# A change to a kernel

A Trainium2 kernel in Tile for eight cores. Each change is traced through the code before it is run; then its result is given, and at the end why.

## The inputs

From the reference program:

~~~python
D_MODEL = 1024
BATCH = 1
SEQ = 1024
DEPTH = 1
D_MIX = D_MODEL
D_FOX = D_MIX // 2
D_RET = D_MIX - D_FOX
FOX_HEADS = 8
FOX_HEAD_DIM = D_FOX // FOX_HEADS
RET_HEADS = 4
RET_HEAD_DIM = D_RET // RET_HEADS
D_FF = 2816
BLOCK_Q = 128
RET_CHUNK = 128
ROPE_BASE = 10000.0
LN_EPS = 1e-5
N_MOD = 9
DEEPNORM_ALPHA = (2.0 * DEPTH) ** 0.25
DEEPNORM_BETA = (8.0 * DEPTH) ** -0.25
FFN_RES_WEIGHT = 0.5
SPLITS = [D_FOX, 2 * D_FOX, 3 * D_FOX, 3 * D_FOX + FOX_HEADS,
          3 * D_FOX + FOX_HEADS + D_RET, 3 * D_FOX + FOX_HEADS + 2 * D_RET,
          3 * D_FOX + FOX_HEADS + 3 * D_RET]
D_IN_PROJ = 3 * D_FOX + FOX_HEADS + 4 * D_RET
kernel_name = "fox_retnet_hymba_macaron_deepnorm_adaln"
_first_inputs = setup_float32
_narrow_inputs = setup_float32
~~~

The reference program's inputs, by name, type and shape, before any split over the cores:

~~~text
x: bfloat16 [1, 1024, 1024]
c: bfloat16 [1, 1024]
w_ada: bfloat16 [1, 1024, 9216]
b_ada: bfloat16 [1, 9216]
ffn1_w_gate: bfloat16 [1, 1024, 2816]
ffn1_w_up: bfloat16 [1, 1024, 2816]
ffn1_w_down: bfloat16 [1, 2816, 1024]
ln1_g: bfloat16 [1, 1024]
ln1_b: bfloat16 [1, 1024]
w_in: bfloat16 [1, 1024, 3592]
fox_b_f: bfloat16 [1, 8]
ret_gn_g: bfloat16 [1, 512]
ret_gn_b: bfloat16 [1, 512]
w_o: bfloat16 [1, 1024, 1024]
ln2_g: bfloat16 [1, 1024]
ln2_b: bfloat16 [1, 1024]
ffn2_w_gate: bfloat16 [1, 1024, 2816]
ffn2_w_up: bfloat16 [1, 1024, 2816]
ffn2_w_down: bfloat16 [1, 2816, 1024]
ln3_g: bfloat16 [1, 1024]
ln3_b: bfloat16 [1, 1024]
~~~

## The kernel

This version passes the check below. Parts that the changes do not touch are left out, as marked.

~~~python
from contextlib import ExitStack
from itertools import islice
import numpy as np
import ml_dtypes
from concourse import bass, mybir
from concourse.libnrt import (
    PhysicalAddress,
    get_dma_mask_from_physical,
    logical_to_physical_core_id,
)
BF = mybir.dt.bfloat16
F32 = mybir.dt.float32
# ... lines 13 to 16 left out
D = 1024
P = 128
KT = 8
FF = 1408
MT = 11
# ... lines 22 to 25 left out
FCH = [(0, 256), (256, 384), (640, 384), (1024, 384)]
# ... lines 27 to 34 left out
def input_shard_spec():
    ax = ("core_a", "core_b", "hbm")
    return {
        "c": (None, ax),
        "w_ada": (None, ax, None),
# ... lines 40 to 96 left out
def phys_of_rank(arm, rank):
    base = arm.logical - arm.logical % 8
    return logical_to_physical_core_id(base + rank, arm.node_id_4, trn_type="TRN2")
# ... lines 100 to 114 left out
def pair_send(tc, cc, out, in_, sem):
    for arm in tc.SwitchCoreId([POOL], n=128):
# ... lines 117 to 119 left out
        cc.remote_dma_fused(
            [
                bass.RemoteDMATransfer(
                    dma_engine_mask=mask,
                    src=in_,
                    dst=bass.Dst(out, rid=p.rid, pnc=p.pnc, write_sem=sem.sem),
# ... lines 126 to 128 left out
def group_send(tc, cc, in_, sem, ranks_of, slot_of, per):
    for arm in tc.SwitchCoreId([POOL], n=256):
# ... lines 131 to 134 left out
        for r in members:
            pa = PhysicalAddress.from_phys(phys_of_rank(arm, r))
            tr.append(
                bass.RemoteDMATransfer(
                    dma_engine_mask=engines_for(arm, rank, members, r, per),
                    src=in_,
                    dst=bass.Dst(out, rid=pa.rid, pnc=pa.pnc, write_sem=sem.sem),
# ... lines 142 to 144 left out
def kernel(tc, ins, outs):
# ... lines 146 to 148 left out
    g = pid // 2
    hp = pid % 2
    cst_d = nc.inline_tensor(const_table(), name="cst_tab")
    step_d = nc.inline_tensor(step_table(), name="step_tab")
    tab_d = nc.inline_tensor(core_table(), name="core_tab")
    def after(later, earlier):
        tc.add_manual_dep(
            later.ins,
            earlier.ins.name,
            mybir.DependencyInfo(mybir.DependencyClass.Sync, mybir.DependencyReason.DATA),
            reason="paced load",
        )
    with ExitStack() as es:
        sb = es.enter_context(tc.sbuf_pool(name="sb", bufs=1))
        wp = es.enter_context(tc.sbuf_pool(name="wp", bufs=1))
# ... lines 164 to 171 stand in the diff
            pe_last[0] = nc.tensor.matmul(*a, **k)
        def turn_pe(*a, **k):
            pe_last[0] = nc.tensor.transpose(*a, **k)
        zero = sb.tile([P, 512], BF, name="zero", tag="mix")
# ... lines 176 to 182 stand in the diff
                nc.tensor.matmul(o, still[0][:, 0:P], still[0], start=True, stop=True)
        def recv_after(inst):
            if not ordered[0]:
                after(inst, pe_last[0])
        rm = [rp.tile([P, 8, n], F32, name=f"rm{n}") for n in (16, 24, 32)]
        rpr = [[rp.tile([P, D], BF, name=f"rpr{s}{b}") for b in range(2)] for s in range(2)]
        rpr.append(rpr[0])
        rpk = [rp.tile([P, 4, PKW], BF, name=f"rpk{b}") for b in range(2)]
        rst = [rp.tile([P, 4, 256], BF, name=f"rst{b}") for b in range(2)]
        finall = rp.tile([P, 8, D], BF, name="finall")
        adab = finall[:].rearrange("p a b -> p (a b)")
        shared = [t[:] for t in rm] + [t[:] for r in rpr[:2] for t in r] + [t[:] for t in rpk + rst] + [finall[:]]
        cc = es.enter_context(
            tc.collective(replica_groups=[list(range(8))], shared_outs=shared, sems=24)
# ... lines 197 to 199 left out
        def sem():
            return sems.pop(0)
        paced = []
        hold = [None]
        def wload(out_, in_, lag=2):
            i = nc.sync.dma_start(out=out_, in_=in_)
            if hold[0] is not None:
                after(i, hold[0])
                hold[0] = None
            elif len(paced) >= lag:
                after(i, paced[-lag])
            paced.append(i)
            return i
# ... lines 213 to 216 left out
        nc.sync.dma_start(out=cin[:], in_=ins["c"][0, :].unsqueeze(1))
        ada = sb.tile([P, 2048], BF, name="ada", tag="ff")
        nc.sync.dma_start(out=ada[:], in_=ins["w_ada"][0, :, 0:2048])
# ... lines 220 to 225 left out
        nc.scalar.dma_start(out=vrow[:], in_=ins["b_ada"][0, :].rearrange("(a b) -> a b", b=P))
        lrow = sb.tile([32, P], BF, name="lrow")
        xr = [sb.tile([P, D], BF, name=f"xr{b}", tag=f"xa{b}") for b in range(2)]
        row = [g * 128, (7 - g) * 128]
        for b in range(2):
            nc.sync.dma_start(out=xr[b][:], in_=ins["x"][0, bass.ds(row[b], 128), :])
# ... lines 232 to 237 left out
        def small_loads():
            for j, n in enumerate(("ln1_g", "ln1_b", "ln2_g", "ln2_b")):
                nc.sync.dma_start(
                    out=lrow[8 * j : 8 * j + 8, :], in_=ins[n][0, :].rearrange("(a b) -> a b", b=P)
                )
            nc.sync.dma_start(out=tab[:], in_=tab_d[bass.ds(pid, 1), :, :].squeeze(0))
            nc.sync.dma_start(
                out=step[:].rearrange("p a b -> p (a b)"),
                in_=step_d[bass.ds(pid, 1), :].squeeze(0).partition_broadcast(P),
            )
            nc.sync.dma_start(out=gnb[:, 0, :], in_=ins["ret_gn_g"][0, :].partition_broadcast(P))
            nc.sync.dma_start(out=gnb[:, 1, :], in_=ins["ret_gn_b"][0, :].partition_broadcast(P))
            nc.sync.dma_start(out=bfc[:], in_=ins["fox_b_f"][0, bass.ds(hp * 4, 4)].partition_broadcast(P))
        still_late = cst[:, 0:388]
        def gu_tile(i):
            return wp.tile([P, 2, KT, FCH[i][1]], BF, name=f"gu{i}", tag=f"gu{i}")
        def load_gu(tag, t, i, parts=(0, 1)):
            c0, cs = FCH[i]
            for j in parts:
                n = ("gate", "up")[j]
                src = ins[f"{tag}_w_{n}"][0, :, c0 : c0 + cs].rearrange("(k p) c -> p k c", p=P)
                wload(t[:, j, :, :], src)
        def lk(gu, j, k, m):
            c = m * P
            for (c0, cs), w in zip(FCH, [gu[i] for i in range(4)]):
                if c0 <= c < c0 + cs:
                    return w[:, j, k, c - c0 : c - c0 + P]
        def load_dn(tag, n):
            d = wp.tile([P, MT, 512], BF, name=f"dw{n}", tag=f"dw{n}")
            src = ins[f"{tag}_w_down"][0, :, n * 512 : n * 512 + 512].rearrange("(m p) c -> p m c", p=P)
            for m0, m1 in ((0, 6), (6, 11)):
                wload(d[:, m0:m1, :], src[:, m0:m1, :])
            return d
        brow = {}
        def load_brow(q):
            for n in ("g", "b"):
                t = sb.tile([P, D], BF, name=f"br{q}{n}", tag=f"br{q % 2}{n}")
                wload(t[:], ins[f"ln{q}_{n}"][0, :].partition_broadcast(P))
                brow[q, n] = t
        gu1 = [gu_tile(i) for i in range(4)]
        load_gu("ffn1", gu1[0], 0, parts=(0,))
# ... lines 279 to 281 left out
        def ada_mm(q, src):
            n = c0s[q + 1] - c0s[q]
            p = mm("p_ada_mm")
            for j in range(n):
                mmul(p[:, j : j + 1], src[:, j * P : (j + 1) * P], cact[:], start=True, stop=True)
            t = sb.tile([P, n], F32, name=f"adap{q}")
            cp = nc.vector.tensor_copy(t[:], p[:, 0:n])
            s = sem()
            group_send(tc, cc, t[:], s, lambda r: list(range(8)), lambda r: rm[q][:, r, :], 2)
            cc.wait_inc(s, 16, acquire=[rm[q][:]])
            return cp
        def ada_sum(q):
            c0, c1 = c0s[q], c0s[q + 1]
            recv_after(
                nc.vector.tensor_reduce(mod[:, c0:c1], rm[q][:].rearrange("p r f -> p f r"), axis=AX.X, op=ALU.add)
            )
            nc.vector.tensor_tensor(mod[:, c0:c1], mod[:, c0:c1], vcol[:, c0:c1], ALU.add)
            if q:
                nc.vector.tensor_copy(modb[:, c0:c1], mod[:, c0:c1])
# ... lines 301 to 303 left out
        def gate_rows(q, c0, scale):
            t = sb.tile([P, D], BF, name=f"gb{q}", tag=f"gb{q % 2}")
            for n in range(2):
                p = mm("p_gate_rows")
                for k in range(4):
                    col = c0 + n * 4 + k
# ... lines 310 to 319 left out
            a = sb.tile([P, 8], F32, name=f"lnA{q}")
            b = sb.tile([P, 8], F32, name=f"lnB{q}")
            s_ = sb.tile([P, 8], F32, name=f"lnS{q}")
            nc.vector.tensor_scalar(s_[:], mod[:, sc : sc + 8], 1.0, None, ALU.add)
            nc.vector.tensor_tensor(a[:], s_[:], vcol[:, lg : lg + 8], ALU.mult)
            nc.vector.tensor_tensor(b[:], s_[:], vcol[:, lg + 8 : lg + 16], ALU.mult)
            nc.vector.tensor_tensor(b[:], b[:], mod[:, sh : sh + 8], ALU.add)
            AB[q] = (a, b)
        spin(8)
        cp0 = ada_mm(0, ada)
        hold[0] = cp0
        load_gu("ffn1", gu1[0], 0, parts=(1,))
        for i in range(1, 4):
            load_gu("ffn1", gu1[i], i)
# ... lines 334 to 341 stand in the diff
            for k in range(KT):
                turn_pe(p[:, k, :], xr[b][:, k * P : (k + 1) * P], ident)
            (nc.vector.tensor_copy if b == 0 else nc.scalar.copy)(xT[:, :, b * P : (b + 1) * P], p[:])
        vp = mm("p_vrow", BF, [P, 1024])
        turn_pe(vp[:, 0:72], vrow[:], ident[0:72, 0:72])
        spin(7)
        nc.scalar.copy(vcol[:, 0:72], vp[:, 0:72])
        ada_sum(0)
        sc1 = sb.tile([P, 8], F32, name="sc1")
        nc.vector.tensor_scalar(sc1[:], mod[:, 8:16], 1.0, None, ALU.add)
        hT1 = sb.tile([P, KT, 256], BF, name="hT1", tag="hh")
        for k in range(KT):
            if k % 4 != 3:
                nc.vector.tensor_scalar(
                    hT1[:, k, :], xT[:, k, :], sc1[:, k : k + 1], mod[:, k : k + 1], ALU.mult, ALU.add
                )
            else:
                nc.scalar.activation(
                    hT1[:, k, :], xT[:, k, :], ACTF.Identity, bias=mod[:, k : k + 1], scale=sc1[:, k : k + 1]
                )
        diag = sb.tile([P, 10, P], BF, name="diag")
        nc.gpsimd.memset(adab[:, 7168:8192], 0.0)
        for c in range(10):
            nc.gpsimd.tensor_scalar(diag[:, c, :], ident, tab[:, 268 + c : 269 + c], None, ALU.mult)
        lfx = []
        for b in range(2):
            t = sb.tile([P, 2, 4, 32], BF, name=f"lfx{b}")
            nc.gpsimd.memset(t[:], 0.0)
            lfx.append(t)
        ff1 = sb.tile([P, MT, 256], BF, name="ff1", tag="ff")
        for m in range(9):
            p = mm("p_ln_cols")
            for j in range(2):
                for k in range(KT):
# ... lines 376 to 382 stand in the diff
            p = mm("p_gate_up")
            for i in range(nm):
                for j in range(2):
                    for k in range(KT):
                        mmul(
                            p[:, (j * nm + i) * P : (j * nm + i + 1) * P],
                            lk(gu, j, k, m0 + i),
                            hT[:, k, b * P : (b + 1) * P],
                            start=k == 0,
# ... lines 392 to 400 stand in the diff
                nc.scalar.activation(t[:, 0:w], p[:, 0:w], ACTF.Silu)
            nc.vector.tensor_tensor(
                ff[:, m0 : m0 + nm, b * P : (b + 1) * P],
                t[:, 0:w].rearrange("p (a b) -> p a b", a=nm),
                p[:, w : 2 * w].rearrange("p (a b) -> p a b", a=nm),
                ALU.mult,
            )
        gate_up(gu1, hT1, ff1, 0, 9, 2, False)
        ada_mm(1, adab[:, 0:3072])
        wi = ins["w_in"][0, :, :].rearrange("(k p) c -> p k c", p=P)
        WIN = (
            (((1024, 256), (1536, 4)), 260),
            (((0, 256), (512, 256)), 512),
# ... lines 414 to 427 stand in the diff
                for g_ in list(gens):
                    if next(g_, gens) is gens:
                        gens.remove(g_)
        mhalf = sb.tile([P, 2], F32, name="mhalf")
        nc.gpsimd.memset(mhalf[:], -0.5)
        mark = sb.tile([P, 1], F32, name="mark")
        def marker():
            return nc.gpsimd.memset(mark[:], 0.0)
# ... lines 436 to 454 stand in the diff
                pair_send(tc, cc, self.rv[:, sl], self.s[:, sl], sm)
                cc.wait_inc(sm, 16, acquire=[self.rv[:, sl]])
            def part(self, n, nmm, lhs, rhs):
                self.mm(n, nmm, lhs, rhs)
                self.send(n)
            def resid_add(self, n, eng):
                sl = slice(n * 512, (n + 1) * 512)
                eng.tensor_tensor(self.y[:, sl], self.resid[:, sl], self.s[:, sl], ALU.add)
                self.own.append(n)
            def half_norm(self, n):
                sl = slice(n * 512, (n + 1) * 512)
                if n not in self.own:
                    self.resid_add(n, nc.vector)
                recv_after(nc.vector.tensor_tensor(self.y[:, sl], self.y[:, sl], self.rv[:, sl], ALU.add))
                self.halves.append(n)
                return nc.vector.bn_stats(self.st[:, n, :], self.y[:, sl])
            def norm(self, cols=None):
                weave(self.norm_steps(cols))
                return self.z
            def norm_steps(self, cols=None):
                y, st = self.y, self.st
# ... lines 476 to 489 stand in the diff
                    nc.vector.tensor_scalar(z[:], y[:], ag[:, 0:1], r[:], ALU.subtract, ALU.mult)
                else:
                    nc.vector.scalar_tensor_tensor(
                        z[:], y[:, cols], ag[:, 0:1], brow[3, "g"][:, cols], ALU.subtract, ALU.mult
                    )
                    yield
                    nc.vector.scalar_tensor_tensor(z[:], z[:], r[:], brow[3, "b"][:, cols], ALU.mult, ALU.add)
                yield
        def next_h(q, b, z, hT):
            A, B = AB[q]
            dv, ac = (0, 1, 2, 3), (4, 5, 6, 7)
            pp = {}
            for ks in (dv, ac):
                p = mm("p_next_h", BF, [P, KT, P])
                for k in ks:
                    turn_pe(p[:, k, :], z[:, k * P : (k + 1) * P], ident)
                pp[ks] = p
            for k in dv:
                nc.vector.tensor_scalar(
                    hT[:, k, b * P : (b + 1) * P], pp[dv][:, k, :], A[:, k : k + 1], B[:, k : k + 1], ALU.mult, ALU.add
                )
            for k in ac:
                nc.scalar.activation(
                    hT[:, k, b * P : (b + 1) * P], pp[ac][:, k, :], ACTF.Identity, bias=B[:, k : k + 1], scale=A[:, k : k + 1]
                )
        def affine(dst, z, q, eng=None):
            e = eng or nc.vector
            i = e.tensor_tensor(dst, z[:], brow[q, "g"][:], ALU.mult)
            recv_after(i)
            e.tensor_tensor(dst, dst, brow[q, "b"][:], ALU.add)
            return i
# ... lines 521 to 528 stand in the diff
            ada_sum(1)
            gate_rows(0, 16, 0.5 / ALPHA)
            ln_cols(0, 24, 32, 72)
            R[0].send(0)
        down1(0, 0, False)
        lvp = mm("p_lrow", BF, [P, 1024])
        turn_pe(lvp[:, 0:32], lrow[:], ident[0:32, 0:32])
        nc.scalar.copy(vcol[:, 72:104], lvp[:, 0:32])
# ... lines 537 to 550 stand in the diff
            qT.append(sb.tile([P, 4, P], BF, name=f"qT{b}"))
            rqT.append(sb.tile([P, 2, 2, P], BF, name=f"rqkT{b}"))
            rv.append(sb.tile([P, 256], BF, name=f"rv{b}"))
            rgx.append(sb.tile([P, 256], BF, name=f"rgx{b}"))
            sgs.append(sb.tile([P, 2, 256], BF, name=f"sg{b}"))
        def heads(t, h0):
            return t[:, 0:512].rearrange("p (h k) -> p h k", h=4)[:, h0:4:2, :]
        def vaug(t):
            return t[:, 512:772].rearrange("p (h d) -> p h d", h=4)
        for b in range(2):
            nc.gpsimd.memset(vaug(pk[b])[:, :, 64:65], 1.0)
            for o, h0 in ((96, 0), (32, 1)):
                r = slice(o, o + 32)
                nc.gpsimd.tensor_copy(heads(pk[b], h0)[r], tab[r, 280 + b : 281 + b].unsqueeze(1).to_broadcast([32, 2, P]))
            for o, h0 in ((64, 0), (0, 1)):
                r = slice(o, o + 32)
                nc.gpsimd.tensor_copy(
                    qT[b][r, h0:4:2, :], cst[r, 384 + h0 : 388 : 2].unsqueeze(2).to_broadcast([32, 2, P])
                )
        qrs = [None, None]
        quad = lambda r: [2 * q + r % 2 for q in range(4)]
        def hs(b, k):
            return hT2[:, k, b * P : (b + 1) * P]
        nlfs = [None, None]
        def ip1(b):
# ... lines 576 to 584 stand in the diff
        def ip1b(b):
            nlf = nlfs[b]
            lp = pk[b][:, 772:780].rearrange("p (s h) -> p s h", s=2)
            nc.vector.tensor_copy(lp[:, 0, :], nlf[:])
            nc.vector.tensor_tensor(lp[:, 1, :], nlf[:], lp[:, 0, :], ALU.subtract)
            for a, h0 in ((2, 0), (0, 1)):
                nc.vector.tensor_copy(
                    lfx[b][:, :, a, 0:4].rearrange("p s (h d) -> p s h d", h=2),
                    lp[:, :, h0:4:2].unsqueeze(3).to_broadcast([P, 2, 2, 2]),
                )
        def ip2(b):
            p2 = mm("p_ip2")
            for j in (2, 3, 0, 1):
                for k in range(KT):
                    mmul(
                        p2[:, j * P : (j + 1) * P], wqk[:, k, j * P : (j + 1) * P], hs(b, k), start=k == 0, stop=k == KT - 1
                    )
            for o, h0 in ((0, 0), (64, 1)):
                r = slice(o, o + 64)
                nc.scalar.copy(heads(pk[b], h0)[r], p2[r, 256:512].rearrange("p (a b) -> p a b", a=2))
            for o, h0 in ((0, 0), (64, 1)):
                r = slice(o, o + 64)
                nc.scalar.mul(qT[b][r, h0:4:2, :], p2[r, 0:256].rearrange("p (a b) -> p a b", a=2), HD**-0.5)
            if b == 1:
                nc.scalar.activation(warm[:], nlfs[1][:, 0:1], ACTF.Exp)
        def ip2b(b, between=None):
            pkb = pk[b]
            pn = mm("p_ip2b")
            for s in range(2):
# ... lines 614 to 620 stand in the diff
            for o, h0 in ((64, 0), (0, 1)):
                r = slice(o, o + 32)
                nc.vector.scalar_tensor_tensor(
                    heads(pkb, h0)[r],
                    hi[r, :].unsqueeze(1).to_broadcast([32, 2, P]),
                    tab[r, 282:283],
                    pn[r, 0:128].unsqueeze(1).to_broadcast([32, 2, P]),
                    ALU.mult,
                    ALU.add,
                )
            sm = sem()
            group_send(
                tc, cc, pkb[:], sm, quad,
                (lambda r: rpk[0][:, r // 2, :]) if b == 0 else (lambda r: rpk[1][:, 3 - r // 2, :]),
                4,
            )
            cc.wait_inc(sm, 16, acquire=[rpk[b][:]])
# ... lines 638 to 653 stand in the diff
                    qk[:, 2 + hh, :], p3[:, 256 + hh * P : 384 + hh * P], tab[:, 256 + 2 * b + hh : 257 + 2 * b + hh]
# ... lines 655 to 661 stand in the diff
                (nc.gpsimd, "rtp", t2, t1, ALU.add, qr[:, :, 64:128]),
# ... lines 663 to 670 stand in the diff
            qrs[b] = qr
        def ip4(b, part=None):
            p4 = halves("ip4", b, wrv, part)
            if part == 0:
                return
            nc.scalar.copy(rv[b][:], p4[:, 0:256])
            nc.scalar.copy(rgx[b][:], p4[:, 256:512])
        def ip5(b):
            qr = qrs[b]
            pst = mm("p_ip5")
            for hh in range(2):
                mmul(
                    pst[:, hh * P : (hh + 1) * P], qr[:, 2 + hh, :], rv[b][:, hh * P : (hh + 1) * P], start=True, stop=True
                )
            pt = mm("p_ip5", BF, [P, 4, P])
            for j in range(4):
                turn_pe(pt[:, j, :], qr[:, j, :], ident)
            stt = sb.tile([P, 256], BF, name=f"st{b}", tag="stt")
            nc.scalar.copy(stt[:], pst[:, 0:256])
            sm = sem()
            group_send(
                tc, cc, stt[:], sm, quad,
                (lambda r: rst[0][:, r // 2, :]) if b == 0 else (lambda r: rst[1][:, 3 - r // 2, :]),
                4,
            )
            cc.wait_inc(sm, 16, acquire=[rst[b][:]])
# ... lines 697 to 707 stand in the diff
                nc.gpsimd.tensor_tensor(t[:], t[:], rgx[b][:], ALU.mult)
                nc.gpsimd.tensor_tensor(sg[:], t[:], rgx[b][:], ALU.add)
            nc.gpsimd.tensor_tensor(sgs[b][:, 0, :], sg[:], gnb[:, 0, :], ALU.mult)
            nc.gpsimd.tensor_tensor(sgs[b][:, 1, :], sg[:], gnb[:, 1, :], ALU.mult)
        mixs, mixT = {}, {}
        slots = [[(0, c) for c in range(3)], [(0, c) for c in range(4)] + [(1, c) for c in range(3)]]
        runs = [[(0, 3, 0)], [(0, 4, 0), (4, 3, 1)]]
        class Att:
            def __init__(self, b):
                self.b = b
                self.ns = len(slots[b])
                self.sp, self.nm, self.pe, self.pT = {}, {}, {}, {}
# ... lines 720 to 726 stand in the diff
                        for o in (32, 96):
                            mmul(
                                pt[o : o + 32, 0:4],
                                step[:, 3 * b + j, :],
                                rpk[t][:, s_, 772 + 4 * s : 776 + 4 * s],
# ... lines 732 to 740 stand in the diff
                    recv_after(
# ... lines 742 to 747 stand in the diff
                for r, _ in parts:
                    nc.vector.scalar_tensor_tensor(bm[r], bh[r], tab[r, 283:284], bo[r], ALU.mult, ALU.add)
                yield
                for r, h0 in parts:
                    nc.vector.tensor_copy(qT[b][r, h0:4:2, :], bm[r, h0:4:2].unsqueeze(2).to_broadcast([32, 2, P]))
            def score(self, h):
# ... lines 754 to 760 stand in the diff
                mmul(o, qT[b][kr, h, :], pk[b][kr, hb], start=False, stop=False)
                mmul(o, qT[b][nr, h, :], pk[b][nr, hb], start=False, stop=True)
                for s0, n, t in runs[b]:
                    mmul(sp[:, s0 : s0 + n, :], qT[b][:, h, :], rpk[t][:, 0:n, hb], start=True, stop=True)
# ... lines 765 to 784 stand in the diff
                cp(pT[:, 0 : ns + 1, :], ptp[:, 0 : ns + 1, :])
                self.pT[h] = pT
# ... lines 787 to 793 stand in the diff
                        if c == ns
                        else rpk[slots[b][c][0]][:, slots[b][c][1], 512 + h * 65 : 577 + h * 65]
                    )
                    mmul(
                        self.po[:, h * 65 : (h + 1) * 65], self.pT[h][:, c, :], v, start=c == 0, stop=c == ns
# ... lines 799 to 805 stand in the diff
                    mixs[b][:, 0:256].rearrange("p (h d) -> p h d", h=4),
                    po[:, :, 0:64],
                    den[:].unsqueeze(2).to_broadcast([P, 4, 64]),
                    ALU.mult,
                )
        sTs, states = [None, None], [None, None]
        def ret_state(b, between=None):
            sl = slots[b]
            psS = mm("p_ret_state")
            for c, (t, s_) in enumerate(sl):
                mmul(
                    psS[:, 0:256], diag[:, 3 * b + c, :], rst[t][:, s_, :], start=c == 0, stop=c == len(sl) - 1
                )
            psT = mm("p_ret_state")
            for hh in range(2):
                mmul(
                    psT[:, hh * P : (hh + 1) * P], rqT[b][:, 1, hh, :], rqT[b][:, 0, hh, :], start=True, stop=True
# ... lines 823 to 831 stand in the diff
            sTs[b], states[b] = sT, state
        pros = {}
        def ret_out(b):
            sT, state = sTs[b], states[b]
            pro = mm("p_ret_out")
            for hh in range(2):
                o = pro[:, hh * P : (hh + 1) * P]
                mmul(o, sT[:, hh, :], rv[b][:, hh * P : (hh + 1) * P], start=True, stop=False)
                mmul(o, rqT[b][:, 0, hh, :], state[:, hh, :], start=False, stop=True)
            pros[b] = rm[2][:].rearrange("p a b -> p (a b)")
            nc.scalar.copy(pros[b], pro[:, 0:256])
# ... lines 843 to 864 stand in the diff
                    pro[:, hh * P : (hh + 1) * P],
                    ag[:, hh, 0:1],
                    rs[hh],
                    ALU.subtract,
                    ALU.mult,
                )
            yield
            nc.vector.tensor_tensor(z[:], z[:], sgs[b][:, 0, :], ALU.mult)
            yield
            nc.vector.tensor_tensor(mixs[b][:, 256:512], z[:], sgs[b][:, 1, :], ALU.add)
            yield
        def mix_turn(b):
            mixT[b] = sb.tile([P, 4, P], BF, name=f"mixT{b}", tag="mixT")
            for j in (2, 0):
                p = mm("p_mix_turn", BF, [P, 4, P])
# ... lines 880 to 882 left out
        def mix_out(b):
            r = Red(1, b, x2[b])
            for n in range(2):
                r.part(n, 4, lambda i: mixT[b][:, i, :], lambda i, n: wo[:, i, n * 512 : n * 512 + 512])
            return r
        ip1(0)
        R[1].half_norm(0)
        R[1].half_norm(1)
        ip2(0)
        ip1b(0)
        zB = R[1].norm()
        ip3(0, 0)
        ip2b(0)
        ip3(0, 1)
# ... lines 897 to 902 stand in the diff
        A_, B_ = Att(0), Att(1)
        still[0] = still_late
        es.enter_context(tc.manual_schedule(engines={PE, SP, DVE, ACT, POOL}))
        ordered[0] = True
        ip1(1)
        ip1b(1)
        ip2(1)
        ip2b(1, lambda: weave(A_.bias()))
        ip3(1, 0)
        hold[0] = pe_last[0]
        load_brow(1)
        wo = wp.tile([P, 4, D], BF, name="wo")
        for j in range(2):
            wload(
                wo[:, 2 * j : 2 * j + 2, :],
                ins["w_o"][0, bass.ds(hp * 256 + 512 * j, 256), :].rearrange("(a p) c -> p a c", p=P),
            )
        gu2 = {}
        def next_gu(i, parts=(0, 1)):
            if i not in gu2:
                gu2[i] = gu_tile(i)
            load_gu("ffn2", gu2[i], i, parts)
# ... lines 925 to 967 left out
        bias = B_.bias()
        next(bias)
        weave(gn, bias)
        affine(x2[0][:], zA, 1, nc.gpsimd)
# ... lines 972 to 981 left out
        RA = mix_out(0)
# ... lines 983 to 1011 left out
        hT3 = sb.tile([P, KT, 256], BF, name="hT3", tag="hh")
        x3 = [sb.tile([P, D], BF, name=f"x3{b}", tag=f"xa{b}") for b in range(2)]
        next_h(1, 0, zAn, hT3)
# ... lines 1015 to 1017 left out
        ff2 = sb.tile([P, MT, 256], BF, name="ff2", tag="ff")
        def gu(b, pair):
            gate_up(gu2, hT3, ff2, b, 2 * pair, min(2, MT - 2 * pair), True)
        gu(0, 0)
        T(7, dve)
        weave(gn)
        gu(0, 1)
        V(7)
        B_.finish()
        gu(0, 2)
# ... lines 1028 to 1034 left out
        gu(0, 3)
        gate_rows(2, 64, 0.25 / ALPHA)
        zA = zAn
        def down(b, between=None):
            r = Red(2, b, x3[b])
            for n in range(2):
                r.part(n, MT, lambda i: ff2[:, i, b * P : (b + 1) * P], lambda i, n: W2[n][:, i, :])
                if n == 0:
                    between(r)
            return r
        hcols = bass.ds(hp * 512, 512)
        def final_mask(arm, rank):
            ph0 = phys_of_rank(arm, 0)
            masks = [get_dma_mask_from_physical(phys_of_rank(arm, r), ph0) & 0xFFFF for r in range(8)]
            far = min(masks, key=lambda m: bin(m).count("1"))
            return far if masks[rank] != 0xFFFF or far == 0xFFFF else 0xFFFF & ~far
        def final(b, z, per_slot=False):
            sms = [sem() for _ in range(4)] if per_slot else [sem()] * 4
            fb = finall[:, 4 * b : 4 * b + 4, :]
            for arm in tc.SwitchCoreId([POOL], n=256):
# ... lines 1055 to 1058 left out
                c0 = rank % 2 * 512
                cc.remote_dma_fused(
                    [
                        bass.RemoteDMATransfer(
                            dma_engine_mask=final_mask(arm, rank),
                            src=z[:],
                            dst=bass.Dst(
                                finall[:, 4 * b + slot, c0 : c0 + 512], rid=pa.rid, pnc=pa.pnc, write_sem=sms[slot].sem
# ... lines 1067 to 1085 left out
        gu(0, 4)
        zB = RB.norm()
        gu(0, 5)
        RA = down(0, lambda r: next_h(1, 1, zB, hT3))
        affine(x3[0][:], zA, 2, nc.gpsimd)
        gu(1, 0)
        gu(1, 1)
        RA.half_norm(0)
        RA.half_norm(1)
        gu(1, 2)
        zA = RA.norm(hcols)
        fA = final(0, zA)
        affine(x3[1][:], zB, 2, nc.gpsimd)
        gu(1, 3)
        gu(1, 4)
        gu(1, 5)
# ... lines 1102 to 1113 left out
~~~

## The check

Each version is built for the chip and then run in the instruction-level simulator with its race detector on. The run must end, and the outputs must be finite and agree with the reference within bounds. A version can fail by a data race, a semaphore race, a deadlock, NaN or inf, wrong values, a read of memory that it has not written, or a refusal by the build. The simulator fills memory that was never written with NaN and refuses most reads of bytes that still belong to an earlier tile. Tile gives a tile its slot at its first write; tiles of one tag take their slots in the order in which the code first writes them, while other ready work may be reordered; a deadlock over slots is found when the kernel is built. The race detector takes semaphore waits and drains, with what follows from them, as order. Queue order serves between TensorE's matmuls and transposes, except in the row-tile case below; on another engine it does not order a compute instruction's write after an earlier compute instruction's read, whatever the distance. It also counts as data races, when nothing orders them, two engines on one PSUM bank and 32-partition quadrant, reads included; two matmuls from different row tiles of one tiling mode into one bank and quadrant; and two Pool instructions in which different Q7 cores both read or both write the same 16 partitions, the cores being counted from each operand's start partition. A wait on an engine's compute instruction covers its earlier compute instructions. Most reads of SBUF or PSUM bytes last written under another tensor's name are refused, padding included.

## Change 1, to the kernel above

~~~diff
--- before.py
+++ after.py
@@ -164,8 +164,23 @@
         rp = es.enter_context(tc.sbuf_pool(name="rp", bufs=1))
         wk = es.enter_context(tc.sbuf_pool(name="wk", bufs=1))
         ps = es.enter_context(tc.psum_pool(name="ps", bufs=1))
-        def mm(name, dt=F32, shape=None):
-            return ps.tile(shape or [P, 512], dt, name=name, tag="mm", bufs=4)
+        turns = {}
+        def wtile(shape, dt, name, tag=None, bufs=1):
+            tag = tag or name
+            turns[tag] = k = turns.get(tag, -1) + 1
+            return wk.tile(shape, dt, name=name, tag=f"{tag}_{k % bufs}", bufs=1)
+        bank_age, bank_pins = [0, 1, 2, 3], {}
+        def mm(name, dt=F32, shape=None, pin=None):
+            i = min((j for j in range(4) if j not in bank_pins.values()), key=lambda j: bank_age[j])
+            bank_age[i] = max(bank_age) + 1
+            if pin:
+                bank_pins[pin] = i
+            return ps.tile(shape or [P, 512], dt, name=name, tag=f"mm{i}", bufs=1)
+        def unpin(pin):
+            bank_age[bank_pins.pop(pin)] = max(bank_age) + 1
+        def score_tile():
+            turns["s"] = k = turns.get("s", -1) + 1
+            return ps.tile([P, 8, P], F32, name="spt", tag=f"s{k % 2}", bufs=1)
         pe_last = [None]
         ordered = [False]
         def mmul(*a, **k):
@@ -176,7 +191,7 @@
         nc.vector.memset(zero[:], 0.0)
         still = [zero[:]]
         def spin(n):
-            t = ps.tile([P, 8, P], F32, name="spt", tag="s", bufs=2)
+            t = score_tile()
             for _ in range(n):
                 w = still[0].shape[-1]
                 o = t[:].rearrange("p a b -> p (a b)")[:, 0:w]
@@ -334,8 +349,6 @@
         wload(adab[:, 0:3072], ins["w_ada"][0, :, 2048:5120])
         small_loads()
         W1 = [load_dn("ffn1", n) for n in range(2)]
-        for c0 in (3072, 5120):
-            wload(adab[:, c0 : c0 + 2048], ins["w_ada"][0, :, c0 + 2048 : c0 + 4096])
         xT = sb.tile([P, KT, 256], BF, name="xT", tag="hx")
         for b in range(2):
             p = mm("p_ln_cols", BF, [P, KT, P])
@@ -376,7 +389,7 @@
                     mmul(
                         p[:, j * 256 : j * 256 + 256], lk(gu1, j, k, m), hT1[:, k, :], start=k == 0, stop=k == KT - 1
                     )
-            t = wk.tile([P, 256], BF, name="sil", bufs=3)
+            t = wtile([P, 256], BF, name="sil", bufs=3)
             nc.scalar.activation(t[:], p[:, 0:256], ACTF.Silu)
             nc.vector.tensor_tensor(ff1[:, m, :], t[:], p[:, 256:512], ALU.mult)
         def gate_up(gu, hT, ff, b, m0, nm, tanh):
@@ -392,9 +405,9 @@
                             stop=k == KT - 1,
                         )
             w = nm * P
-            t = wk.tile([P, 256], BF, name="sil", bufs=3)
+            t = wtile([P, 256], BF, name="sil", bufs=3)
             if tanh:
-                th = wk.tile([P, 256], F32, name="tng", tag="f1k", bufs=4)
+                th = wtile([P, 256], F32, name="tng", tag="f1k", bufs=4)
                 nc.scalar.activation(th[:, 0:w], p[:, 0:w], ACTF.Tanh, scale=0.5)
                 nc.vector.scalar_tensor_tensor(t[:, 0:w], th[:, 0:w], 1.0, p[:, 0:w], ALU.add, ALU.mult)
             else:
@@ -414,14 +427,15 @@
             (((1544, 256), (2056, 256)), 512),
             (((2568, 256), (3080, 256)), 512),
         )
-        def load_win(i):
+        win = {}
+        def load_win(i, j):
             parts, n = WIN[i]
-            t = wp.tile([P, KT, n], BF, name=f"win{i}", tag=f"gu{i}")
-            off = 0
-            for base, w in parts:
-                wload(t[:, :, off : off + w], wi[:, :, bass.ds(hp * w + base, w)], 3)
-                off += w
-            return t
+            if i not in win:
+                win[i] = wp.tile([P, KT, n], BF, name=f"win{i}", tag=f"gu{i}")
+            off, (base, w) = j * parts[0][1], parts[j]
+            wload(win[i][:, :, off : off + w], wi[:, :, bass.ds(hp * w + base, w)], 3)
+        for i, j in ((0, 0), (0, 1), (1, 0)):
+            load_win(i, j)
         def weave(*gens):
             gens = list(gens)
             while gens:
@@ -436,19 +450,20 @@
         class Red:
             def __init__(self, stage, b, resid):
                 self.stage, self.b, self.resid = stage, b, resid
-                self.s = wk.tile([P, D], BF, name="spart", bufs=2)
-                self.y = wk.tile([P, D], BF, name="ysum", bufs=2)
+                self.s = wtile([P, D], BF, name="spart", bufs=2)
+                self.y = wtile([P, D], BF, name="ysum", bufs=2)
                 self.rv = rpr[stage][b]
-                self.st = wk.tile([P, 2, 6], F32, name="bnst", bufs=2)
+                self.st = wtile([P, 2, 6], F32, name="bnst", bufs=2)
                 self.halves, self.own, self.p = [], [], {}
-            def mm(self, n, nmm, lhs, rhs, between=None):
-                p = mm("p_part")
+            def mm(self, n, nmm, lhs, rhs, between=None, at=5):
+                p = mm("p_part", pin=(self, n))
                 for i in range(nmm):
-                    if between and i == nmm // 2:
+                    if between and i == at:
                         between()
                     mmul(p[:], lhs(i), rhs(i, n), start=i == 0, stop=i == nmm - 1)
                 self.p[n] = p
             def send(self, n):
+                unpin((self, n))
                 sl = slice(n * 512, (n + 1) * 512)
                 self.last = nc.vector.tensor_tensor(self.s[:, sl], self.p[n][:], gb[self.stage][:, sl], ALU.mult)
                 sm = sem()
@@ -476,14 +491,14 @@
                 for n in range(2):
                     if n not in self.halves:
                         self.half_norm(n)
-                ag = wk.tile([P, 2], F32, name="bnag", bufs=2)
+                ag = wtile([P, 2], F32, name="bnag", bufs=2)
                 nc.vector.bn_aggr(ag[:], st[:].rearrange("p a b -> p (a b)"))
                 yield
-                r = wk.tile([P, 1], F32, name="rstd", bufs=2)
+                r = wtile([P, 1], F32, name="rstd", bufs=2)
                 nc.gpsimd.tensor_scalar(r[:], ag[:, 1:2], EPS / ALPHA**2, None, ALU.add)
                 nc.gpsimd.tensor_tensor(r[:], r[:], mhalf[:, 0:1], ALU.pow)
                 w = D if cols is None else 512
-                z = wk.tile([P, w], BF, name="zn", bufs=2, tag="zn" if cols is None else "qkraw")
+                z = wtile([P, w], BF, name="zn", bufs=2, tag="zn" if cols is None else "qkraw")
                 self.z = z
                 if cols is None:
                     yield
@@ -521,8 +536,8 @@
         hT2 = sb.tile([P, KT, 256], BF, name="hT2", tag="hx")
         x2 = [sb.tile([P, D], BF, name=f"x2{b}") for b in range(2)]
         R = [Red(0, b, xr[b]) for b in range(2)]
-        def down1(b, n, send=True, between=None):
-            R[b].mm(n, MT, lambda i: ff1[:, i, b * P : (b + 1) * P], lambda i, n: W1[n][:, i, :], between)
+        def down1(b, n, send=True, between=None, at=5):
+            R[b].mm(n, MT, lambda i: ff1[:, i, b * P : (b + 1) * P], lambda i, n: W1[n][:, i, :], between, at)
             if send:
                 R[b].send(n)
         def gates1():
@@ -537,14 +552,16 @@
         gate_up(gu1, hT1, ff1, 1, 9, 2, False)
         down1(0, 1, between=gates1)
         hold[0] = R[0].last
-        wvl, wqk, wrq, wrv = [load_win(i) for i in range(4)]
+        for i, j in ((1, 1), (2, 0), (2, 1), (3, 0), (3, 1)):
+            load_win(i, j)
+        wvl, wqk, wrq, wrv = [win[i] for i in range(4)]
+        for c0 in (3072, 5120):
+            wload(adab[:, c0 : c0 + 2048], ins["w_ada"][0, :, c0 + 2048 : c0 + 4096])
         R[0].half_norm(0)
         R[0].half_norm(1)
         zA = R[0].norm()
         down1(1, 0)
-        down1(1, 1)
-        next_h(0, 0, zA, hT2)
-        ada_mm(2, adab[:, 3072:7168])
+        down1(1, 1, True, lambda: next_h(0, 0, zA, hT2), 9)
         qT, pk, rqT, rv, sgs, rgx = [], [], [], [], [], []
         for b in range(2):
             pk.append(sb.tile([P, PKW], BF, name=f"pk{b}"))
@@ -576,9 +593,9 @@
             p1 = mm("p_ip1")
             for k in range(KT):
                 mmul(p1[:, 0:260], hs(b, k), wvl[:, k, :], start=k == 0, stop=k == KT - 1)
-            xl = wk.tile([P, 4], F32, name="xl")
+            xl = wtile([P, 4], F32, name="xl")
             nc.vector.tensor_tensor(xl[:], p1[:, 256:260], bfc[:], ALU.add)
-            nlf = wk.tile([P, 4], F32, name="nlf")
+            nlf = wtile([P, 4], F32, name="nlf")
             nc.scalar.activation(nlf[:], xl[:], ACTF.Softplus, scale=-1.0)
             nc.scalar.copy(vaug(pk[b])[:, :, 0:64], p1[:, 0:256].rearrange("p (h d) -> p h d", h=4))
             nlfs[b] = nlf
@@ -614,7 +631,7 @@
                 mmul(
                     pn[:, 0:128], lfx[b][:, s, :, :].rearrange("p a b -> p (a b)"), tri, start=s == 0, stop=s == 1
                 )
-            hi = wk.tile([P, P], BF, name="nchi", bufs=2)
+            hi = wtile([P, P], BF, name="nchi", bufs=2)
             nc.vector.tensor_copy(hi[:], pn[:, 0:128])
             if between:
                 between()
@@ -638,16 +655,18 @@
         opened = {}
         def halves(name, b, w, part):
             if part in (0, None):
-                opened[name, b] = mm("p_" + name)
+                opened[name, b] = mm("p_" + name, pin=(name, b))
             p = opened[name, b]
             for k in range(KT) if part is None else range(4 * part, 4 * part + 4):
                 mmul(p[:], hs(b, k), w[:, k, :], start=k == 0, stop=k == KT - 1)
+            if part != 0:
+                unpin((name, b))
             return p
         def ip3(b, part=None):
             p3 = halves("ip3", b, wrq, part)
             if part == 0:
                 return
-            qk = wk.tile([P, 4, P], BF, name="qkraw", bufs=2)
+            qk = wtile([P, 4, P], BF, name="qkraw", bufs=2)
             nc.scalar.copy(qk[:, 0:2, :].rearrange("p a b -> p (a b)"), p3[:, 0:256])
             for hh in range(2):
                 nc.scalar.mul(
@@ -655,7 +674,7 @@
                 )
             cosb = tab[:, b * 128 : b * 128 + 64].unsqueeze(1).to_broadcast([P, 4, 64])
             sinb = tab[:, b * 128 + 64 : b * 128 + 128].unsqueeze(1).to_broadcast([P, 4, 64])
-            qr = wk.tile([P, 4, P], BF, name="qrot", bufs=2)
+            qr = wtile([P, 4, P], BF, name="qrot", bufs=2)
             t1, t2 = qk[:, :, 0:64], qk[:, :, 64:128]
             for eng, tag, u, w, op, o in (
                 (nc.vector, "rtd", t1, t2, ALU.subtract, qr[:, :, 0:64]),
@@ -663,8 +682,8 @@
             ):
                 if b == 1:
                     eng = nc.gpsimd
-                ta = wk.tile([P, 4, 64], F32, name=tag + "a", tag="f1k", bufs=4)
-                tb = wk.tile([P, 4, 64], F32, name=tag + "b", tag="f1k", bufs=4)
+                ta = wtile([P, 4, 64], F32, name=tag + "a", tag="f1k", bufs=4)
+                tb = wtile([P, 4, 64], F32, name=tag + "b", tag="f1k", bufs=4)
                 eng.tensor_tensor(ta[:], u, cosb, ALU.mult)
                 eng.tensor_tensor(tb[:], w, sinb, ALU.mult)
                 eng.tensor_tensor(o, ta[:], tb[:], op)
@@ -697,11 +716,11 @@
             (nc.vector.tensor_copy if b == 0 else nc.scalar.copy)(rqT[b][:].rearrange("p a b c -> p (a b) c"), pt[:])
         tanhs = {}
         def gate_a(b):
-            tanhs[b] = wk.tile([P, 256], F32, name="tnh", tag="f1k", bufs=4)
+            tanhs[b] = wtile([P, 256], F32, name="tnh", tag="f1k", bufs=4)
             recv_after(nc.scalar.activation(tanhs[b][:], rgx[b][:], ACTF.Tanh, scale=0.5))
         def gate_b(b):
             t = tanhs[b]
-            sg = wk.tile([P, 256], BF, name="sgt", bufs=2)
+            sg = wtile([P, 256], BF, name="sgt", bufs=2)
             if b == 0:
                 nc.vector.scalar_tensor_tensor(sg[:], t[:], 1.0, rgx[b][:], ALU.add, ALU.mult)
             else:
@@ -720,7 +739,7 @@
                 self.po = None
             def bias(self):
                 b, ns = self.b, self.ns
-                pt = mm("p_bias")
+                pt = mm("p_bias", pin=("bias", b))
                 for j in range(ns):
                     t, s_ = slots[b][j]
                     for s in range(2):
@@ -732,9 +751,9 @@
                                 start=j == 0 and s == 0,
                                 stop=j == ns - 1 and s == 1,
                             )
-                bo = wk.tile([P, 4], F32, name="bo", bufs=2)
-                bh = wk.tile([P, 4], BF, name="bh", bufs=2)
-                bm = wk.tile([P, 4], BF, name="bm", bufs=2)
+                bo = wtile([P, 4], F32, name="bo", bufs=2)
+                bh = wtile([P, 4], BF, name="bh", bufs=2)
+                bm = wtile([P, 4], BF, name="bm", bufs=2)
                 parts = [(slice(96, 128), 0), (slice(32, 64), 1)]
                 yield
                 for r, _ in parts:
@@ -742,6 +761,7 @@
                         nc.vector.tensor_scalar(bo[r], pt[r, 0:4], -1.0, tab[r, 278 + b : 279 + b], ALU.mult, ALU.add)
                     )
                 yield
+                unpin(("bias", b))
                 for r, _ in parts:
                     nc.vector.tensor_copy(bh[r], bo[r])
                 yield
@@ -754,7 +774,7 @@
                 b, ns = self.b, self.ns
                 ko, no = (64, 0) if h % 2 else (0, 64)
                 kr, nr = slice(ko, ko + 64), slice(no, no + 32)
-                sp = ps.tile([P, 8, P], F32, name="spt", tag="s", bufs=2)
+                sp = score_tile()
                 o = sp[:, ns, :]
                 hb = slice(h * P, (h + 1) * P)
                 mmul(o, ident, trineg, start=True, stop=False)
@@ -765,20 +785,20 @@
                 self.sp[h] = sp
             def top(self, h):
                 ns, sp = self.ns, self.sp[h]
-                nm = wk.tile([P, 1], F32, name="nm", bufs=2)
+                nm = wtile([P, 1], F32, name="nm", bufs=2)
                 nc.vector.tensor_reduce(
                     nm[:], sp[:, 0 : ns + 1, :].rearrange("p c k -> p (c k)"), axis=AX.X, op=ALU.max, negate=True
                 )
                 self.nm[h] = nm
             def expo(self, h):
                 ns, sp, nm = self.ns, self.sp[h], self.nm[h]
-                pe = wk.tile([P, 8, P], BF, name="pexp", bufs=2)
+                pe = wtile([P, 8, P], BF, name="pexp", bufs=2)
                 nc.scalar.activation(pe[:, 0 : ns + 1, :], sp[:, 0 : ns + 1, :], ACTF.Exp, bias=nm[:])
                 self.pe[h] = pe
             def turn(self, h, cp):
                 ns = self.ns
                 pe = self.pe[h]
-                pT = wk.tile([P, 8, P], BF, name="pT", bufs=2)
+                pT = wtile([P, 8, P], BF, name="pT", bufs=2)
                 ptp = mm("p_turn", BF, [P, 8, P])
                 for c in range(ns + 1):
                     turn_pe(ptp[:, c, :], pe[:, c, :], ident)
@@ -787,7 +807,7 @@
             def value(self, h):
                 b, ns = self.b, self.ns
                 if self.po is None:
-                    self.po = mm("p_po")
+                    self.po = mm("p_po", pin=("po", b))
                 for c in range(ns + 1):
                     v = (
                         pk[b][:, 512 + h * 65 : 577 + h * 65]
@@ -799,7 +819,8 @@
                     )
             def finish(self):
                 b, ns = self.b, self.ns
-                den = wk.tile([P, 4], F32, name="den", bufs=2)
+                unpin(("po", b))
+                den = wtile([P, 4], F32, name="den", bufs=2)
                 po = self.po[:, 0:260].rearrange("p (h d) -> p h d", h=4)
                 nc.vector.reciprocal(den[:], po[:, :, 64])
                 nc.vector.tensor_tensor(
@@ -823,9 +844,9 @@
                 )
             if between:
                 between()
-            state = wk.tile([P, 2, P], BF, name="state", bufs=2)
+            state = wtile([P, 2, P], BF, name="state", bufs=2)
             nc.scalar.copy(state[:].rearrange("p a b -> p (a b)"), psS[:, 0:256])
-            sT = wk.tile([P, 2, P], BF, name="sTm", bufs=2)
+            sT = wtile([P, 2, P], BF, name="sTm", bufs=2)
             nc.vector.tensor_tensor(
                 sT[:], psT[:, 0:256].rearrange("p (a b) -> p a b", a=2), tri.unsqueeze(1).to_broadcast([P, 2, P]), ALU.mult
             )
@@ -843,22 +864,22 @@
         def group_norm(b):
             pro = pros[b]
             mixs[b] = sb.tile([P, 512], BF, name=f"mix{b}", tag="mix")
-            ag = wk.tile([P, 2, 2], F32, name="gag", bufs=2)
+            ag = wtile([P, 2, 2], F32, name="gag", bufs=2)
             sts = []
             for hh in range(2):
-                st = wk.tile([P, 6], F32, name="gst", bufs=2)
+                st = wtile([P, 6], F32, name="gst", bufs=2)
                 nc.vector.bn_stats(st[:], pro[:, hh * P : (hh + 1) * P])
                 sts.append(st)
             yield
             for hh in range(2):
                 nc.vector.bn_aggr(ag[:, hh, :], sts[hh][:])
             yield
-            r = wk.tile([P, 2], F32, name="gr", bufs=2)
+            r = wtile([P, 2], F32, name="gr", bufs=2)
             nc.gpsimd.tensor_tensor(r[:], ag[:, :, 1], tab[:, 264 + 2 * b : 266 + 2 * b], ALU.add)
             nc.gpsimd.tensor_tensor(r[:], r[:], mhalf[:], ALU.pow)
             rs = [r[:, 0:1], r[:, 1:2]]
             yield
-            z = wk.tile([P, 256], BF, name="gnz", bufs=2)
+            z = wtile([P, 256], BF, name="gnz", bufs=2)
             for hh in range(2):
                 nc.vector.tensor_scalar(
                     z[:, hh * P : (hh + 1) * P],
@@ -897,6 +918,7 @@
         ip4(0)
         next_h(0, 1, zB, hT2)
         ip5(0)
+        ada_mm(2, adab[:, 3072:7168])
         ada_sum(2)
         ln_cols(1, 48, 56, 88)
         recv_after(nc.vector.tensor_scalar(gnb[:], gnb[:], 0.5, None, ALU.mult))
~~~

### Trace

1. Hunks in order.
 - Pools: `wtile` replaces rotating `wk` tiles by tags `{tag}_{k%bufs}`. `mm` picks one of the tags mm0..mm3 by age, with pins. `score_tile` uses s0/s1.
 - `spin` uses `score_tile`.
 - Two `adab` loads (columns 3072:7168) leave the early load list.
 - The `sil`, `tng`, `spart`, `ysum`, `bnst`, `bnag`, `rstd`, `zn`, `xl`, `nlf`, `nchi`, `qkraw`, `qrot`, `f1k`, attention and norm tiles become `wtile`.
 - `load_win(i, j)` loads one part. (0,0), (0,1), (1,0) move ahead of `down1(0, 0, False)`. The other five and the two `adab` loads follow `hold[0] = R[0].last`.
 - `Red.mm` pins its bank and takes `at`. `send` unpins.
 - `next_h(0, 0, zA, hT2)` moves inside `down1(1, 1)` at trip 9. `ada_mm(2)` moves to just after `ip5(0)`.
 - `halves`, `bias` and `po` gain pin and unpin.

2. Space. PSUM was four one-bank `mm` tiles plus two `[P, 8, P]` F32 tiles of 4 KiB (two banks each). It is now mm0..mm3 plus s0, s1: 4 + 4 = 8 banks, as the Trainium skill's PSUM page gives. SBUF keeps as many slots per old tag. `f1k` tiles are all 1 KiB per partition, and `qkraw` and the narrow `zn` are both 512 BF elements. No growth. The key "s" in `turns` is no `wtile` tag in the printed lines, so the counters do not mix.

3. Bank choice. With ages [0,1,2,3] the first four calls give 0, 1, 2, 3, then 0 again. The comprehension is empty only when four pins are open.
 - `down1(0, 0, False)` pins (R0,0). `lvp` and `gate_up` then use two of the three others. `down1(0, 1, between=gates1)` pins (R0,1), so two banks stay free. Inside `gates1`, `gate_rows` takes one tile for each of n = 0, 1, which fits. `R[0].send(0)` unpins the first, and `send(1)` the second after the loop.
 - `at=5` equals the old `11 // 2`, so `gates1` keeps its place.
 - `down1(1, 1, True, ..., 9)`: only (R1,1) is pinned, and `next_h` takes two of the other three. The open group's bank cannot be picked, so a transpose cannot touch the half-built sum. This matters because the Trainium skill's PSUM page says a transpose of 2-byte elements clears the bank's bits. The pin closes that.

4. Does an unpin ahead of the read let a later tile in early? `send` runs `unpin((self, n))`, then reads `self.p[n][:]` before any other `mm` call, and the tile's release still waits for its accessors. `halves` unpins at the last part, and `ip3`/`ip4` read `p3`/`p4` before another `mm`. In `bias` both `pt` reads precede `unpin(("bias", b))`. `finish` unpins and reads `po` at once. No tile is replaced while its reader is yet to be written.

5. Unpinned tiles held over another `mm`.
 - `pn` in `ip2b(1, ...)` is live over `weave(A_.bias())`, which takes one other bank, since `pn`'s bank is the youngest.
 - `ret_state` holds `psS` and `psT` over `between()`. If `ip3(1, 0)` and `po` are both pinned, only two banks remain, and an `mm` in `between` would take `psS` before its copy. The calls are in lines left out, so this stays an unseen risk. Four simultaneous pins likewise cannot be shown from the printed lines.

6. Fixed rotation. Does a long-lived tile block a newcomer?
 - `f1k`: `ip3(0)` takes indices 0..3. If `gate_a(0)` is next it takes slot 0, and `ip3(1)` takes 1, 2, 3, 0. Its last tile then waits for `gate_b(0)`, a VectorE read that depends on ScalarE's tanh and `rgx[0]`, not on `ip3(1)` by data. A cycle would need a particular order in left-out lines.
 - `zn`: stage 0 takes 0, 1 and stage 1 takes 0, 1. `affine(x2[0][:], zA, 1, nc.gpsimd)` reads the old `zA` before `RA = mix_out(0)`. Stage 2 uses `hcols`, hence `qkraw`.
 - `spart`/`ysum`: `Red` objects are created b = 0, 1 in each stage, so b = 0 has slot 0 and b = 1 slot 1 each time; R[0] is finished by then.
 - `s`: `spin` may sit on a slot whose score is still being read. PE then waits on `expo`, which needs earlier scores.

7. Weights in halves. `win0` takes tag gu0 and `win1` gu1, so their first writes wait for `gu1[0]` and `gu1[1]` to be released. A question is whether the later `gate_up(gu1, hT1, ff1, 1, 9, 2, False)` still reads them. It uses m = 9, 10, columns 1152..1407, which lie in chunk `(1024, 384)`, so only `gu1[3]`. `gu1[0]` holds m = 0, 1 and `gu1[1]` m = 2..4, all read in `for m in range(9)`. `win2` and `win3` are loaded after that `gate_up`, so no cycle forms.
 Offsets: j = 1 gives 256 in every entry. `win0` writes 0:256 and 256:260; the others write 0:256 and 256:512. Every column read by `wvl`..`wrv` is written under the same tile, and `wi` is defined above the loop.

8. Pacing. The three early loads chain by lag 3 on earlier loads. `hold[0] = R[0].last` is taken by load (1,1), and `R[0].last` is the multiply of `send(1)`, which needs W1, already queued ahead on SP, and no later load. The `adab` loads follow with lag 2. No load waits on work that needs a later SP entry.

9. `adab` loaded late. `ada_mm(1, adab[:, 0:3072])` reads columns loaded early. `ada_mm(2, adab[:, 3072:7168])` is 32 blocks of 128 = 4096 columns, which the two 2048-column loads fill before it in program order. The Pool memset at 7168:8192 does not overlap.
 Does a peer's `final` write into `finall` meet this read? The peer's `gate_rows(2, ...)` needs `ada_sum(2)`, which needs this core's send of `t`, which follows the copy of the matmul result. The read therefore precedes any peer's final result, through waits.

10. `ada_mm(2)` semaphore. Eight senders at 2 each give 16, matching `cc.wait_inc(s, 16, ...)`. The number of `sem()` calls is unchanged and the new order is alike on all cores. Each core sends before it waits, so no cross-core cycle arises. `ada_sum(2)` still comes next and reads `rm[2]` after the acquire. The later reuse `pros[b] = rm[2]` is behind all arrivals. `AB[1]` is still built before `next_h(1, ...)`.

11. Moved `next_h`. It needs `AB[0]`, set by `ln_cols(0, ...)` in `gates1`, and `zA`, set before `down1(1, 0)`. `hT2` replaces `xT` in tag hx, and `xT`'s readers built `hT1` long before. PE stops at trip 9 until `zA`; that needs only the partner's R[0] sends, issued earlier, and the half-norms' `recv_after` names an earlier PE instruction. The first reader of `hT2` for b = 0 is `ip1(0)`, afterwards.

12. Weighing. No visible line gives a failure. What remains is a slot deadlock from fixed banks or slots in the left-out interleaving, with `ret_state`'s `between` first. The riskiest new access is the transposes inside the open `p_part` group, closed by `pin=(self, n)`; next is the early write of `win0`/`win1`, closed by the chunk arithmetic of step 7. The forecast is a pass.

Verdict before the run: it passes the check (chance of passing: 81 in 100).

### Result

The version passed the check.

## Why change 1 passed

A near version deadlocked:

~~~text
concourse.bass_interp.DeadlockException: Deadlock detected!
Tile p_gate_rows_1115 (needed by I-1116, InstMatmult from kernel.py::187) is waiting for a slot of tag 'mm3' of pool 'ps' (bufs=1); all of that tag's slots are held by p_part_1054.
If the tiles on a line above must be live at the same time, raise bufs= for their tag or give some of them another tag.
Core 0, ins I-1117, InstMatmult from kernel.py::187 deadlocked waiting for instruction I-1116, InstMatmult from kernel.py::187 to start in instruction I-1117
Core 0, ins I-1118, InstMatmult from kernel.py::187 deadlocked waiting for instruction I-1117, InstMatmult from kernel.py::187 to start in instruction I-1118
[cut]
~~~

From that version to this one:

~~~diff
--- before.py
+++ after.py
@@ -457,12 +457,12 @@
                 self.halves, self.own, self.p = [], [], {}
             def mm(self, n, nmm, lhs, rhs, between=None, at=5):
-                p = mm("p_part", pin=self)
+                p = mm("p_part", pin=(self, n))
                 for i in range(nmm):
                     if between and i == at:
                         between()
                     mmul(p[:], lhs(i), rhs(i, n), start=i == 0, stop=i == nmm - 1)
-                unpin(self)
                 self.p[n] = p
             def send(self, n):
+                unpin((self, n))
                 sl = slice(n * 512, (n + 1) * 512)
                 self.last = nc.vector.tensor_tensor(self.s[:, sl], self.p[n][:], gb[self.stage][:, sl], ALU.mult)
@@ -740,5 +740,5 @@
             def bias(self):
                 b, ns = self.b, self.ns
-                pt = mm("p_bias")
+                pt = mm("p_bias", pin=("bias", b))
                 for j in range(ns):
                     t, s_ = slots[b][j]
@@ -762,4 +762,5 @@
                     )
                 yield
+                unpin(("bias", b))
                 for r, _ in parts:
                     nc.vector.tensor_copy(bh[r], bo[r])
~~~

The riskiest place is the R[0] first half. `down1(0, 0, False)` fills a bank and leaves its reader, `R[0].send(0)`, for the end of `gates1`. The line that keeps it right is `pin=(self, n)`, with `unpin((self, n))` only in `send`: `mm` cannot hand that bank out until the multiply reading `self.p[n]` is the next instruction written.

The near version unpinned at the end of `Red.mm`, which made the bank the youngest but free. Three calls follow: `lvp`, the `gate_up` for b = 1, and the `p_part` of `down1(0, 1, ...)`. They take the other three banks. The first `gate_rows` tile in `gates1` then gets the oldest, the held one. The message says this: `p_gate_rows_1115` waits for 'mm3', held by `p_part_1054`. The `bias` pin in the same diff concerns tiles written later, which this message does not name. PE queues behind it, while the release needs `send(0)`, written later and multiplying by `gb[0]`, and `gate_rows(0, 16, 0.5 / ALPHA)` makes the tile that it names `gb{q}`, here `gb0`; the line that stores it in `gb` is left out. So the wait closes on itself.

The deciding rule, from the message and the `bufs=1` in the code, is that a slot is free only after its tile's last accessor, here the read in `send(0)`. In this version two pins leave two banks for the two gate tiles.

On a chip. No chip run of this version is shown, and a pass in the simulator leaves that open.

The trace in hindsight. The forecast was right. Step 3 decided it: with (R0,0) and (R0,1) pinned, two banks stay free for the two `gate_rows` tiles. Step 4 showed that each printed unpin stands just before or after its reads. Neither step named the cycle through `gb[0]` that the pin prevents. Steps 3 and 12 misjudged what the pin guards against at `next_h`. A slot stays with its tile until the tile is released, so at `next_h` a bank picked too early ends in a deadlock like the one above, not in a cleared sum. At that place the ages alone would also spare the open bank, since it is the youngest and `next_h` takes only two. The recount agrees: 4 + 4 banks, columns 1152 to 1407 inside chunk `(1024, 384)`, 32 blocks over 4096 columns, 8 × 2 = 16. Step 5 (`ret_state`'s `between`, four pins at once) and step 6 (`f1k`, and the order of the `Red` objects) rested on left-out lines. The pass settles those doubts for this version's build and simulator run.

To carry over. When rotating PSUM slots become fixed banks chosen by age, count the bank requests between a tile's own request (or its unpin, if it was pinned) and its reader, those inside a group still open included. Where a later request would need that bank before the reader is written, and the reader needs what that request produces, a pin that lasts up to the reader keeps the wait from closing on itself.
